# A change to a kernel

A Trainium2 kernel in raw Bass. Each change is traced through the code before it is run; then its result is given, and at the end why.

## The inputs

From the reference program:

~~~python
D_MODEL = 1024
BATCH = 1
SEQ = 256
DEPTH = 2
N_EVEN = (DEPTH + 1) // 2
N_ODD = DEPTH // 2
MLSTM_HEADS = 4
MLSTM_HEAD_DIM = 128
MLSTM_W = MLSTM_HEADS * MLSTM_HEAD_DIM
MLSTM_CHUNK = 128
CONV_K = 4
NSA_HEADS = 8
NSA_GROUPS = 2
NSA_HPG = NSA_HEADS // NSA_GROUPS
NSA_HEAD_DIM = 64
NSA_W = NSA_HEADS * NSA_HEAD_DIM
NSA_KV_W = NSA_GROUPS * NSA_HEAD_DIM
CMP_LEN = 32
CMP_STRIDE = 16
CMP_HIDDEN = 128
SEL_BLOCK = 64
SEL_TOPK = 16
WINDOW = 512
Q_BLOCK = 128
ROPE_THETA = 500000.0
ROPE_DIM = NSA_HEAD_DIM // 4
EVEN_MIX_W = MLSTM_W + NSA_W
MLSTM_SPLITS = (MLSTM_W,) * 5 + (MLSTM_HEADS, MLSTM_HEADS)
NSA_SPLITS = (NSA_W,) + (NSA_KV_W,) * 6 + (3 * NSA_HEADS, NSA_W)
MLSTM_COLS = sum(MLSTM_SPLITS)
NSA_COLS = sum(NSA_SPLITS)
EVEN_IN_COLS = MLSTM_COLS + NSA_COLS
HGRN_HEADS = 8
HGRN_HEAD_DIM = 128
HGRN_W = HGRN_HEADS * HGRN_HEAD_DIM
HGRN_CHUNK = 64
ODD_IN_COLS = 4 * HGRN_W
EPS = 1e-6
NEG = -1e30
DEPTH_2 = 1
N_META = 16
BLOCK = 128
HEAD_DIM = 64
D_FF = 2816
def setup_inputs(seed=0):
    out = dict(first_inputs(seed))
    for name, value in second_inputs(seed + 1).items():
        if name != "x":
            out[name + "_2"] = value
    return out
def setup_inputs(seed=0):
    import zlib
    import numpy as np
    out = dict(_drawn_inputs(seed))
    spreads = {}
    factors = {'mlstm_conv_b': 8.0,
     'mlstm_head_norm': 8.0,
     'nsa_q_norm': 8.0,
     'nsa_k_norm': 8.0,
     'cmp_k_pos': 8.0,
     'cmp_v_pos': 3.322,
     'hgrn_head_norm': 4.989,
     'ffn1_norm_2': 7.26,
     'mix_norm_2': 4.452,
     'rwkv_w_up_2': 4.806,
     'rwkv_k_k_2': 200.0,
     'rwkv_k_a_2': 3.846,
     'rwkv_lnx_w_2': 195.586,
     'rwkv_lnx_b_2': 194.794,
     'ffn2_norm_2': 27.916,
     'final_norm_2': 22.902}
    for name, (base, spread) in spreads.items():
        noise = np.random.default_rng([zlib.crc32(name.encode()), seed]).standard_normal(out[name].shape)
        drawn = base * np.exp(spread * noise) if base else spread * noise
        out[name] = __import__('jax').numpy.asarray(drawn.astype(out[name].dtype))
    for name, factor in factors.items():
        out[name] = (out[name] * factor).astype(out[name].dtype)
    return out
~~~

## The kernel

This version passes the check below. Parts that the changes do not touch are left out, as marked.

~~~python
from contextlib import ExitStack
import numpy as np
import concourse.bass as bass
from concourse import mybir
F32 = mybir.dt.float32
F32R = mybir.dt.float32r
BF16 = mybir.dt.bfloat16
U32 = mybir.dt.uint32
ALU = mybir.AluOpType
ACT = mybir.ActivationFunctionType
AX = mybir.AxisListType
P = 128
# ... lines 13 to 15 left out
TM = 16
# ... lines 17 to 24 left out
LEVELS = (1, 2, 4, 8, 16, 32, 64)
RW_CHUNK = 64
RW_CHUNKS = [(c, min(RW_CHUNK, TT - c)) for c in range(0, TT, RW_CHUNK)]
RW_LEVELS = LEVELS[1:6]
RW_GROUPS = ((0, 8), (8, 8), (16, 1))
# ... lines 30 to 33 left out
GU_UNITS = 2 * FT
DN_UNITS = FT
P_UNITS = 26
# ... lines 37 to 74 left out
G_P = G_F1 + GU_UNITS + KT
# ... lines 76 to 79 left out
MM_BANKS = 4
def chunk_bank(c):
    return (2, 3, 6, 7)[c]
def drained(owner, g):
    return OWNER[:g + 1].count(owner)
# ... lines 85 to 87 left out
    at, out = 0, {}
# ... lines 89 to 98 left out
ROW, NROW = _offsets([("fbias", 4), ("vs", 128), ("vw", 128), ("v", 512), ("iv", 1024)])
# ... lines 100 to 106 left out
def constants():
# ... lines 108 to 111 left out
    row, col = i[:, None], i[None, :]
# ... lines 113 to 119 left out
    def rope(pos):
        half = 8
        inv = (500000.0 ** (-np.arange(half, dtype=np.float32) / np.float32(half))).astype(np.float32)
# ... lines 123 to 159 left out
    part = [m[np.arange(P) % 64][:, :64] for m in lev[:6]]
# ... lines 161 to 164 left out
def pack(i):
# ... lines 166 to 169 left out
    pair = [np.concatenate([r(64) + 64 * j, r(64) + 64 * (4 + j)]) for j in range(4)]
# ... lines 171 to 181 left out
    at = [0]
# ... lines 183 to 204 left out
    rows = np.concatenate([r(512)] + [512 + pair[j] for j in range(4)])
    w_out = f["ev_w_out"][0][rows].reshape(KT, P, KT, P)
    for half in EO_HALVES:
# ... lines 208 to 227 left out
    for half in PO_HALVES:
# ... lines 229 to 240 left out
    for name, key in (("ffn1", "ffn1_norm_2"), ("mix", "mix_norm_2"), ("ffn2", "ffn2_norm_2"), ("final", "final_norm_2"),
                      ("conv_b", "mlstm_conv_b"), ("mnorm", "mlstm_head_norm"), ("hnorm", "hgrn_head_norm"),
                      ("w0", "rwkv_w0_2"), ("a0", "rwkv_a0_2"), ("k_k", "rwkv_k_k_2"), ("k_a", "rwkv_k_a_2"),
                      ("r_k", "rwkv_r_k_2"), ("lnx_w", "rwkv_lnx_w_2"), ("lnx_b", "rwkv_lnx_b_2")):
# ... lines 245 to 264 left out
    row = np.zeros((1, NROW), np.float32)
# ... lines 266 to 279 left out
ONCE = {
# ... lines 281 to 292 left out
    return (0, 1, 2) if b < TM else (0, 1)
def copied_out(lev, bank):
    return bank + 1 + (4 + 2 * (lev - 1) if lev else 0)
def level_count(li, g):
# ... lines 297 to 302 stand in the diff
SUMMED = {"norm0": 7, "norm1": 7, "ffn1": 7, "mix": 5, "ffn2": 7, "final": 5}
def sums_up_to(tag):
    return sum(SUMMED[n] - 1 for n in NORMS[:NORMS.index(tag) + 1])
def used_by(g):
# ... lines 307 to 318 left out
def program(nc, stream, vec_d, row_d, mat_d, cst_d, x_d, out_d):
    with ExitStack() as ctx:
# ... lines 321 to 323 left out
        def S(name):
            for engine, names in ONCE.items():
                if name in names:
                    name = engine + "_once"
            if name not in sems:
                sems[name] = ctx.enter_context(nc.semaphore(name))
            return sems[name]
# ... lines 331 to 341 left out
        own = ExitStack()
# ... lines 343 to 358 left out
        ps = ctx.enter_context(nc.psum_tensor("ps", [P, 8, 512], F32))
        b1 = ExitStack()
        row = sb("row", [P, NROW], at=b1)
# ... lines 362 to 431 left out
        AR = hT[:].rearrange("p (m w) t -> p m w t", w=2)
# ... lines 433 to 446 left out
        rA = sb("rA", [P, 17, 192], at=rw)
        rN0 = sb("rN0", [P, 17, 64], at=rw)
        rGI = sb("rGI", [P, 2, 17, 64], at=rw)
        rN = sb("rN", [P, 2, 17, 64], at=rw)
        rX = sb("rX", [P, 17, 64], at=rw)
        rWA = sb("rWA", [P, 17, P], at=rw)
        rUM = rWA
        tokv = sb("tokv", [P, 17, 64], at=rw)
        tokb = rN[:].rearrange("p w q t -> p (w q t)")[:, 0:2048].rearrange("p (w g) -> p w g", w=2)
# ... lines 456 to 459 left out
        tailA = tail[:, 0:128].rearrange("p (w t) -> p w t", w=2)
        tailB = tail[:, 128:256].rearrange("p (w t) -> p w t", w=2)
        tailV = tail[:, 256:320]
# ... lines 463 to 475 left out
        def C(name, n=P, rows=P):
            at = CST[name]
            return cst[0:rows, at:at + n] if at < CST1 else cst1[0:rows, at - CST1:at - CST1 + n]
        def mid(ap, n):
            return ap.unsqueeze(1).broadcast_to([ap.shape[0], n, ap.shape[-1]])
        def end(ap, n):
            return ap.unsqueeze(2).broadcast_to([ap.shape[0], ap.shape[1], n])
        def in_order(eng, own):
            n = {}
            def step(ins, sem=own):
                key = next((e for e, names in ONCE.items() if sem in names), sem)
                n[key] = n.get(key, 0) + 1
                assert key == sem or once(sem)[1] == n[key], sem
                ins.then_inc(S(sem), 1)
                eng.wait_ge(S(sem), n[key])
# ... lines 491 to 493 left out
        def _(sp):
# ... lines 495 to 500 left out
            sp.dma_start(row[:], row_d.broadcast_to([P, NROW])).then_inc(S("consts_in"), 16)
# ... lines 502 to 517 left out
        def _(pool):
# ... lines 519 to 540 left out
                nc.gpsimd.tensor_tensor(d[:, :, :, 0:b], kv[:, :, :, 0:b], ends, ALU.add).then_inc(S("lev_d"), 1)
                nc.gpsimd.tensor_tensor(d[:, :, :, b:], cv[:, :, :, b:], ends, ALU.subtract).then_inc(S("lev_d"), 1)
            def inverse_starts():
                one = C("istack", 64).unsqueeze(1).broadcast_to([P, 17, 64])
                pool.wait_ge(S("bk_ready"), 2)
# ... lines 546 to 555 stand in the diff
                    nc.gpsimd.tensor_tensor(rN[:, li % 2], rN0[:], m.unsqueeze(1).broadcast_to([P, 17, 64]),
                                            ALU.mult).then_inc(S("r_n"), 1)
            pool.wait_ge(S("w_split"), 2)
            lows(2, U_H + 20)
            pool.wait_ge(S("key_log"), 2)
            for j in range(20, H_UNITS):
                if j in DECAYS_AT:
                    decays(DECAYS_AT[j])
                if j in V_LOWS:
                    pool.wait_ge(S("w_split"), U_H + j)
                    pool.wait_ge(S("w_split_v"), V_LOWS.index(j) + 1)
# ... lines 567 to 575 left out
        def _(pe):
            def mm(out, lhsT, rhs, start=True, stop=True):
                return nc.tensor.matmul(out, lhsT, rhs, start=start, stop=stop, skip_group_check=True)
# ... lines 579 to 585 left out
            def bank(g):
                if g >= MM_BANKS:
                    who = OWNER[g - MM_BANKS]
                    pe.wait_ge(S("drained_" + who), drained(who, g - MM_BANKS))
# ... lines 590 to 742 left out
            def mlstm_front(h):
# ... lines 744 to 749 left out
                one = C("pick", 512, 4)[:, h * P:(h + 1) * P]
# ... lines 751 to 813 left out
            def turned(p, turn):
                t = p if p < 4 else 4 + 2 * (p - 4) + turn
                pe.wait_ge(S("att_p"), p + 1)
                if t:
                    pe.wait_ge(S("att_pt"), t)
                if t <= 2:
                    pe.wait_ge(S("cmp_tc"), t // 2 + 1)
                for n, (kind, st, g) in enumerate(blocks(p, turn)):
                    m = nc.tensor.transpose(ps[:, 6, n * P:(n + 1) * P],
                                            prob[:, p % 2, g, kind * T + st * P:kind * T + (st + 1) * P], C("ident"))
                m.then_inc(S("att_tr"), 1)
# ... lines 825 to 880 left out
            def level(lev):
                b, half = LEVELS[lev - 1], P // 2
# ... lines 883 to 1001 left out
            def stick_logits(m):
                pe.wait_ge(S("drained_a"), drained("a", G_P + 11 + 3 * m))
# ... lines 1004 to 1008 left out
                for lo, hi, k in ((0, 272, 0), (272, 416, 1), (416, 432, 2)):
                    for e in range(2):
                        rows = slice(64 * e, 64 * e + 64)
# ... lines 1012 to 1016 left out
            def stick_values(j, g):
                pe.wait_ge(S("drained_a"), drained("a", g))
# ... lines 1019 to 1042 left out
            def rwkv():
                pe.wait_ge(S("bk_ready"), 2)
                pe.wait_ge(S("sb_out"), 4)
                halves = [slice(64 * i, 64 * i + 64) for i in range(2)]
# ... lines 1047 to 1049 left out
                def bk(a, j, c, w):
                    return BK[halves[a], j, w, 64 * c:64 * c + 64]
                for p in range(2):
                    for j in whole:
                        for e in range(2):
                            for a in range(2):
                                at = p * 256 + j * 64
                                m = mm(ps[halves[e], 6 + a, at:at + 64], ar(a, j, 2 * p + e, 0), bk(a, j, 2 * p + e, 0))
                    m.then_inc(S("r_ab"), 1)
                pe.wait_ge(S("r_tail"), 2)
                for a in range(2):
                    mm(ps[halves[a], 4, 256:320], tailA[halves[a], 0, :], tailB[halves[a], 0, :])
                    for w in range(2):
# ... lines 1063 to 1079 stand in the diff
                        m = nc.tensor.transpose(ps[:, b, j * P:(j + 1) * P], src(j), C("ident"))
                    return m
                def alpha(p):
                    return lambda j: AR[:, j, 0, p * P:(p + 1) * P]
                def value(p):
# ... lines 1085 to 1180 stand in the diff
                    pe.wait_ge(S("r_r"), 1)
                    pe.wait_ge(S("r_y0c"), 1)
                    for a in range(2):
                        mm(ps[halves[a], 0, 0:64], rUM[halves[a], 16, 64:128], rA[halves[a], 16, 0:64])
                        mm(ps[halves[a], 0, 64:128], rUM[halves[a], 16, 0:64], rA[halves[a], 16, 0:64], False, False)
                        m = mm(ps[halves[a], 0, 64:128], tokv[halves[a], 16, :], rA[halves[a], 16, 128:192], False, True)
# ... lines 1187 to 1249 left out
        def _(act):
            step, act_n = in_order(act, "act_step")
            def func(out, in_, f, sem="act_step", **kw):
                step(nc.scalar.activation(out, in_, f, **kw), sem)
            LOG_EXP = "natural_log_exp_and_others"
            EXP_TANH = "exp_and_others"
            def square(tag, k, c0, n):
                if tag in LATE:
                    act.wait_ge(S("resid_x"), LATE.index(tag) * KT + k + 1)
# ... lines 1259 to 1265 left out
            def norm(tag, n):
                act.wait_ge(S("norm_ss"), NORMS.index(tag) + 1)
# ... lines 1268 to 1499 left out
            def logarithms(part):
                gates, keys = [ps[:, 4 + 2 * i:6 + 2 * i, :].rearrange("p a b -> p (a b)") for i in range(2)]
                half = lambda t, i: t[:, 4 * i:4 * i + 4, :].rearrange("p a b -> p (a b)")
# ... lines 1503 to 1536 left out
            def hgrn():
                nc.scalar.preload_act_table_set(LOG_EXP)
                meta_high()
                second = lambda k0, k1: mix_high("mix_x", KT + k0, range(k0, k1), TM, "second")
# ... lines 1541 to 1562 left out
            def ffn(u0, g0, first, c0):
                d0 = drained("v", g0 - 1)
                def gate(it, f4):
                    ahead(u0 + 2 * f4, it)
                    act.wait_ge(S("ffn_gate"), it * 4 + (first + f4 + 1))
                    act.wait_ge(S("drained_v"), it * 8 + (d0 + 2 * f4 + 1 - 8))
# ... lines 1569 to 1576 left out
                act.wait_ge(S("ffn_th"), first + FT)
            def mixer_in():
                def lora():
                    act.wait_ge(S("drained_v"), drained("v", G_P + 1))
# ... lines 1581 to 1610 left out
                for j in range(P_UNITS):
                    act.wait_ge(S("w_used"), used_by(G_P + j))
                    now = ps[:, (G_P + j) % MM_BANKS, 0:TT]
                    if P_RWKV[j] is None:
                        kind, m = P_STICK[j]
                        func(stick[kind][:, m, 0:TT], now, ACT.Copy, "drained_a", scale=0.125 if kind == "q" else 1.0)
                    else:
                        if n_shift == 0:
                            act.wait_ge(S("sb_pad"), 3)
                        if n_shift >= 4:
                            before = [g for g in range(j) if P_RWKV[g] is not None][n_shift - 4]
                            act.wait_ge(S("drained_v"), drained("v", G_P + before))
# ... lines 1623 to 1641 left out
                    if j - 3 in P_Z:
                        m = P_Z[j - 3]
                        act.wait_ge(S("sb_av"), m + 1)
                        func(mixT[:, m, :], ps[:, 7, 0:TT], ACT.Copy, "sb_out")
                    if j in between:
                        between[j]()
# ... lines 1648 to 1673 stand in the diff
                         ps[:, b:b + 2, :].rearrange("p b (h t) -> p b h t", h=4), ACT.Copy, "r_uc")
                act.wait_ge(S("r_u"), 3)
                func(rUM[:, 16, :], ps[:, 7, 0:P], ACT.Copy, "r_uc")
                for p in range(2):
# ... lines 1678 to 1710 left out
        def _(dve):
            step, dve_n = in_order(dve, "dve_step")
            def tt(out, a, b, op, sem="dve_step"):
                step(nc.vector.tensor_tensor(out, a, b, op), sem)
            def ts(out, a, s1, s2, op0, op1=None, sem="dve_step"):
# ... lines 1716 to 1719 left out
            def stt(out, a, s, b, op0, op1, sem="dve_step"):
                step(nc.vector.scalar_tensor_tensor(out=out, in0=a, scalar=s, in1=b, op0=op0, op1=op1), sem)
            def add_square(tag, k, n):
                dve.wait_ge(S("norm_sq"), NORMS.index(tag) * KT + k + 1)
# ... lines 1724 to 1728 left out
            def norm(tag, c0, n, w):
                i = NORMS.index(tag) * KT
                first = tag == "norm0"
# ... lines 1732 to 1737 left out
                dve.wait_ge(S("norm_rstd"), NORMS.index(tag) + 1)
# ... lines 1739 to 1777 left out
            def drain_pair(g, outs, off):
                dve.wait_ge(S("w_used"), used_by(g + 1))
                for j, out in enumerate(outs):
                    src = ps[:, (g + 1) % MM_BANKS, :].rearrange("p (t u n) -> p t u n", t=2, u=2)[:, :, j, :]
# ... lines 1782 to 1877 left out
            def compress():
                dve.wait_ge(*once("dup_done"))
                for kind in range(2):
                    d = ps[:, 5 + kind, :].rearrange("p (g n j two) -> p two j g n", g=2, n=16, two=2)
                    for a in range(2):
                        at = VEC[("kpos", "vpos")[kind]] + 8 * a
                        for e in range(2):
                            rows = slice(64 * e, 64 * e + 64)
# ... lines 1886 to 1961 left out
                            stt(late_tile(m), out, scale, xT[:, m, c0:TT], ALU.mult, ALU.add, "drained_v")
# ... lines 1963 to 2048 left out
                    dve.sem_inc(S("drained_v"), 1)
# ... lines 2050 to 2075 left out
            def banks_of(lev):
                b = LEVELS[lev - 1]
                m = C("hlev", 7 * P)[:, (lev - 1) * P:lev * P].rearrange("p (n m w) -> p n m w", n=1, w=2 * b)[:, :, :, b:]
                for j in range(2):
                    dve.wait_ge(S("lev_s"), copied_out(lev, j))
                    out = hA[:, 4 * j:4 * j + 4].rearrange("p h t (m w) -> p (h t) m w", w=2 * b)[:, :, :, b:]
                    src = ps[:, 4 + j, :].rearrange("p (n m w) -> p n m w", n=8, w=b)
                    step(nc.vector.copy_predicated(out, m.broadcast_to([P, 8, P // (2 * b), b]).bitcast(U32), src), "lev_a")
            def products(lev):
                b = (LEVELS + (P,))[lev - 1]
                view = lambda ap: ap.rearrange("p (n w) -> p n w", w=2 * b)
                o = view(qkl[:, lev % 2, :])
                flat = lambda t: view(t[:].rearrange("p a b -> p (a b)"))
                dve.wait_ge(S("lev_e"), 2 * lev)
                tt(o[:, :, b:], grown(lev), flat(fQ)[:, :, b:], ALU.mult, "lev_qk")
# ... lines 2091 to 2134 left out
            def ffn(u0, g0, first, c0):
                d0 = drained("v", g0 - 1)
                def pair(it, f4, f):
                    half, prod = fhalf[:, c0:TT], ps[:, (g0 + 2 * f4 + 1) % MM_BANKS, 0:TT - c0]
                    gate = ps[:, (g0 + 2 * f4) % MM_BANKS, 0:TT - c0]
                    dve.wait_ge(S("w_used"), it * 8 + (u0 + 2 * f4 + 1))
                    nc.vector.tensor_tensor(gate, gate, rstd[:, 0:TT - c0], ALU.mult).then_inc(S("ffn_gate"), 1)
                    dve.wait_ge(S("ffn_th"), it * 4 + (first + f4 + 1))
                    dve.wait_ge(S("drained_v"), it * 8 + (d0 + 2 * f4))
                    nc.vector.scalar_tensor_tensor(out=half, in0=fth[:, f4, c0:TT], scalar=1.0,
                                                   in1=gate, op0=ALU.add,
                                                   op1=ALU.mult).then_inc(S("drained_v"), 1)
                    dve.wait_ge(S("drained_v"), it * 8 + (d0 + 2 * f4 + 1))
                    dve.wait_ge(S("w_used"), it * 8 + (u0 + 2 * f4 + 2))
                    nc.vector.tensor_tensor(prod, half, prod, ALU.mult).then_inc(S("ffn_act"), 1)
                    dve.wait_ge(S("ffn_act"), it * 4 + (first + f4 + 1))
                    nc.vector.tensor_copy(fH[:, f, c0:TT], prod).then_inc(S("ffn_hi"), 1)
                    dve.wait_ge(S("ffn_hi"), it * 4 + (first + f4 + 1))
                    nc.vector.tensor_tensor(fL[:, f, c0:TT], prod, fH[:, f, c0:TT].bitcast(F32),
                                            ALU.subtract).then_inc(S("drained_v"), 1)
                    dve.wait_ge(S("drained_v"), it * 8 + (d0 + 2 * f4 + 2))
# ... lines 2156 to 2160 left out
                dve.wait_ge(S("drained_v"), d0 + GU_UNITS)
                dve_n["drained_v"] += GU_UNITS
                residual("mix" if first == 0 else "final", g0 + GU_UNITS, c0, 0.25)
            def mixer_in():
                k = pr[:, 4:8, 1:1 + TT]
                flat = lambda t: t[:].rearrange("p a b -> p (a b)")
                def raw_keys():
                    for j in range(4):
                        ts(pK[:, j, :], k[:, j, :], V("k_k", j), None, ALU.mult, sem="kk_raw" if j == 3 else "dve_step")
# ... lines 2170 to 2196 left out
                def alpha():
                    dve.wait_ge(*once("e_cx"))
                    stt(AR[:, :, 0, :], pK[:], -1.0, pD[:], ALU.mult, ALU.mult)
# ... lines 2200 to 2214 left out
                for j in range(P_UNITS):
                    i = P_RWKV[j]
                    if i is not None:
                        dve.wait_ge(S("shift"), n_shift + 1)
                        stt(pr[:, i, 1:1 + TT], ps[:, (G_P + j) % MM_BANKS, 0:TT], V("nmu", i), pS[:, n_shift % 4, 0:TT],
                            ALU.mult, ALU.add, "drained_v")
# ... lines 2221 to 2229 left out
            def rwkv():
                def late(li):
                    if li < 4:
                        if li == 0:
                            dve.wait_ge(S("sb_out"), 4)
                        mix_split(li, TM)
                        now = pK[:, li, TM:TT]
                        ts(now, pr[:, li, 1 + TM:1 + TT], V("r_k", li), None, ALU.mult)
                        tt(now, now, pr[:, 4 + li, 1 + TM:1 + TT], ALU.mult, "bonus_in" if li == 3 else "dve_step")
                    else:
                        dve.wait_ge(*once("g_th"))
                        ts(pr[:, 13, 1:1 + TT], pr[:, 13, 1:1 + TT], 0.5, 0.5, ALU.mult, ALU.add, "g_in")
# ... lines 2242 to 2273 stand in the diff
                tt(state[:, 1], quarter(chunk_bank(0), 256), decay(0), ALU.mult, "r_state")
# ... lines 2275 to 2280 stand in the diff
                        at = 128 * p + 64 * e
                        tt(rR[:, :, at:at + 64], quarter(4 * p + e, 0), AR[:, :, 1, at:at + 64], ALU.add, "r_r" if e else "dve_step")
                def next_state(c):
                    dve.wait_ge(S("r_s"), c)
                    tt(state[:, (c + 1) % 2], quarter(chunk_bank(c), 256), decay(c), ALU.mult, "r_state")
# ... lines 2286 to 2342 left out
~~~

## The check

Each version is built for the chip and then run in the instruction-level simulator with its race detector on. The run must end, and the outputs must be finite and agree with the reference within bounds. A version can fail by a data race, a semaphore race, a deadlock, NaN or inf, wrong values, a read of memory that it has not written, or a refusal by the build. The simulator fills memory that was never written with NaN and refuses most reads of bytes that still belong to an earlier tile.

## Change 1, to the kernel above

~~~diff
--- before.py
+++ after.py
@@ -297,6 +297,44 @@
     return sum(len(groups_at(b)) for b in RW_LEVELS[:li]) + g + 1
 def last_level(g):
     return max(li for li, b in enumerate(RW_LEVELS) if g in groups_at(b))
+def crossed(q, li):
+    return q < 16 and li >= 1 and (li + q) % 4 >= 2
+def nth(q, alike):
+    return [p for p in range(8 * (q // 8), 8 * (q // 8) + 8) if alike(p) == alike(q)].index(q)
+def in_class(q, li):
+    return nth(q, lambda p: crossed(p, li))
+def in_move(q, li):
+    own = nth(q, lambda p: (crossed(p, li), crossed(p, li + 1)))
+    return own + (2 if crossed(q, li) else 0)
+FIRST_BANKS = ((1, 3), (4, 5))
+def at_x(e, q, li):
+    if q == 16 or li == 0:
+        return e, q, (7, 0) if q == 16 else (2 * (q // 8), 64 * (q % 8))
+    g, k = q // 8, in_class(q, li)
+    return 1 - e if crossed(q, li) else e, 8 * g + 4 * e + k, (2 * g + e, 64 * k)
+def at_g0(e, q, li):
+    if q == 16 or li <= 0:
+        return e, q, (7, 64) if q == 16 else (2 * (q // 8), 64 * (q % 8))
+    g, k, r = q // 8, in_class(q, li), at_x(e, q, li)[0]
+    return e, 8 * g + 4 * r + k, (2 * g + r, 64 * k)
+def at_g1(e, q, li):
+    if q == 16 or li < 0:
+        return e, q, (7, 128)
+    g, k, r = q // 8, in_move(q, li), at_x(e, q, li)[0]
+    place = (FIRST_BANKS[g][r], 64 * k) if li == 0 else (2 * g + r, 256 + 64 * k)
+    return 1 - e if crossed(q, li + 1) else e, 8 * g + 4 * r + k, place
+def turned_count(li, g):
+    return 2 * li + g + 1
+def problems(g, li):
+    if g == 2:
+        return [(e, 16) for e in range(2)]
+    own = range(8 * g, 8 * g + 8)
+    if li == 0:
+        order = sorted(own, key=lambda q: crossed(q, 1))
+        return [(e, q) for q in order for e in range(2)]
+    stays = sorted([q for q in own if not crossed(q, li)], key=lambda q: crossed(q, li + 1))
+    goes = sorted([q for q in own if crossed(q, li)], key=lambda q: crossed(q, li + 1))
+    return [x for a, b in zip(stays, goes) for x in ((0, a), (0, b), (1, b), (1, a))]
 NORMS = ("norm0", "norm1", "ffn1", "mix", "ffn2", "final")
 LATE = ("norm1", "ffn1", "ffn2")
 TINY = 2e-38
@@ -546,10 +584,16 @@
                 pool.wait_ge(S("sb_out"), 4)
                 for i in range(2):
                     nc.gpsimd.tensor_copy(rGI[:, i], one).then_inc(S("r_fill"), 1)
+                def masked(p):
+                    rows = rA[:, 8 * p:8 * p + 8, :]
+                    pool.wait_ge(S("r_raw"), 2 * p + 2)
+                    nc.gpsimd.tensor_tensor(rows, rows, mid(C("rwmask", 192), 8), ALU.mult).then_inc(S("r_mask"), 1)
                 for li in range(5):
                     if li == 0:
                         pool.wait_ge(S("r_n0"), 2)
                         pool.wait_ge(S("r_n0t"), 1)
+                    if li in (2, 4):
+                        masked(li // 2 - 1)
                     if li >= 2:
                         pool.wait_ge(S("r_x"), level_count(li - 2, len(groups_at(RW_LEVELS[li - 2])) - 1))
                     m = C("rlev", 6 * 64)[:, (li + 1) * 64:(li + 2) * 64]
@@ -1063,17 +1107,14 @@
                         m = mm(ps[halves[a], 4, w * 128:w * 128 + 128], tailB[halves[a], w, :],
                                tailA[halves[a], :, :].rearrange("p w t -> p (w t)"))
                 m.then_inc(S("r_mats"), 1)
-                pe.wait_ge(S("drained_v"), drained("v", G_P + P_UNITS - 1))
-                for i, (p, a) in enumerate(((0, 0), (0, 1), (1, 0), (1, 1))):
-                    b = (0, 2, 4, 0)[i]
-                    if i >= 2:
-                        pe.wait_ge(S("r_mask"), i - 1)
+                def mats(p):
                     for j in whole:
                         for w in range(2):
                             for e in range(2):
-                                c, at = 2 * p + e, (j % 2) * 256 + w * 128
-                                m = mm(ps[halves[e], b + j // 2, at:at + 128].rearrange("p (w t) -> p w t", w=2), bk(a, j, c, w),
-                                       AR[halves[a], j, :, 64 * c:64 * c + 64])
+                                for a in range(2):
+                                    c, at = 2 * p + e, (j % 2) * 256 + w * 128
+                                    m = mm(ps[halves[e], 4 * p + 2 * a + j // 2, at:at + 128].rearrange("p (w t) -> p w t", w=2),
+                                           bk(a, j, c, w), AR[halves[a], j, :, 64 * c:64 * c + 64])
                     m.then_inc(S("r_mats"), 1)
                 def turned(b, src):
                     for j in whole:
@@ -1085,96 +1126,131 @@
                     return lambda j: pr[:, 8 + j, 1 + p * P:1 + (p + 1) * P]
                 def key(p, w):
                     return lambda j: BK[:, j, w, p * P:(p + 1) * P]
-                pe.wait_ge(S("r_mask"), 3)
-                turned(3, alpha(0)).then_inc(S("r_tok"), 1)
-                pe.wait_ge(S("r_mask"), 4)
-                turned(5, value(0)).then_inc(S("r_tok"), 1)
-                turned(4, alpha(1)).then_inc(S("r_tok"), 1)
-                pe.wait_ge(S("r_n0"), 2)
-                turned(6, value(1)).then_inc(S("r_tok"), 1)
-                for a in range(2):
-                    mm(ps[halves[a], 7, 0:64], tailA[halves[a], 0, :], C("istack", 64)[halves[a], :])
-                    m = mm(ps[halves[a], 7, 64:128], tailV[halves[a], :], C("istack", 64)[halves[a], :])
-                m.then_inc(S("r_tok"), 1)
                 heads = [(q, 2 * (q % 4) + q // 4) for q in range(8)]
-                for g, b in ((0, 3), (1, 4)):
-                    pe.wait_ge(S("r_mask"), 2 * g + 3)
+                def products(li, g):
+                    pe.wait_ge(S("r_n"), li + 1)
+                    if li == 0:
+                        pe.wait_ge(S("r_first"), (2, 5, 3)[g])
+                    else:
+                        pe.wait_ge(S("r_g"), level_count(li - 1, g))
+                        if g < 2:
+                            pe.wait_ge(S("r_g1"), turned_count(li - 1, g))
+                    for e, q in problems(g, li):
+                        half, _, (b, at) = at_x(e, q, li)
+                        m = mm(ps[halves[half], b, at:at + 64], rN[halves[e], li % 2, q, :],
+                               rGI[halves[e], 0, at_g0(e, q, li - 1)[1], :])
+                    m.then_inc(S("r_x"), 1)
+                def grown_inverses(li, g):
+                    pe.wait_ge(S("r_xc"), level_count(li, g))
+                    if li == 0:
+                        pe.wait_ge(S("r_i"), (3, 4, 5)[g])
+                    for i in range(2 if li != last_level(g) else 1):
+                        for e, q in problems(g, li):
+                            row, slot, _ = at_x(e, q, li)
+                            x, inv = rX[halves[row], slot, :], rGI[halves[row], 1, at_g1(e, q, li - 1)[1], :]
+                            half, _, (b, at) = (at_g0, at_g1)[i](e, q, li)
+                            m = mm(ps[halves[half], b, at:at + 64], x if i else inv, inv if i else x)
+                    m.then_inc(S("r_d"), 1)
+                def first_values(g, b):
+                    pe.wait_ge(S("r_mask"), g + 1)
                     pe.wait_ge(S("r_tokc"), (2, 4)[g])
                     for q, h in heads:
                         for e in range(2):
                             m = mm(ps[halves[e], b, h * 64:h * 64 + 64], rA[halves[e], 8 * g + q, 64:128], tokv[halves[e], 8 * g + h, :])
                     m.then_inc(S("r_w"), 1)
-                pe.wait_ge(S("r_tokc"), 5)
-                for a in range(2):
-                    m = mm(ps[halves[a], 5, 0:64], rA[halves[a], 16, 64:128], tokv[halves[a], 16, :])
-                m.then_inc(S("r_w"), 1)
-                for li, b in enumerate(RW_LEVELS):
-                    pe.wait_ge(S("r_n"), li + 1)
+                pe.wait_ge(S("drained_v"), drained("v", G_P + P_UNITS - 1))
+                mats(0)
+                turned(5, alpha(0)).then_inc(S("r_tok"), 1)
+                pe.wait_ge(S("r_raw"), 1)
+                products(0, 0)
+                pe.wait_ge(S("r_maskt"), 1)
+                pe.wait_ge(S("r_tokc"), 1)
+                pe.wait_ge(S("r_i"), 4)
+                mats(1)
+                pe.wait_ge(S("r_raw"), 2)
+                grown_inverses(0, 0)
+                products(0, 1)
+                pe.wait_ge(S("r_raw"), 4)
+                products(0, 2)
+                grown_inverses(0, 1)
+                grown_inverses(0, 2)
+                for li, b in enumerate(RW_LEVELS[1:], 1):
                     for g in groups_at(b):
-                        if li:
-                            pe.wait_ge(S("r_g"), level_count(li - 1, g))
-                        else:
-                            pe.wait_ge(S("r_i"), g + 1)
-                        q0, n = RW_GROUPS[g]
-                        for q in range(n):
-                            for e in range(2):
-                                m = mm(ps[halves[e], (0, 1, 7)[g], q * 64:q * 64 + 64], rN[halves[e], li % 2, q0 + q, :],
-                                       rGI[halves[e], 0, q0 + q, :])
-                        m.then_inc(S("r_x"), 1)
+                        products(li, g)
+                    if li == 1:
+                        turned(6, value(0)).then_inc(S("r_tok"), 1)
+                    elif li < 4:
+                        pe.wait_ge(S("r_tokc"), li)
+                        turned(6, (alpha, value)[li - 2](1)).then_inc(S("r_tok"), 1)
+                    else:
+                        pe.wait_ge(S("r_tokc"), 5)
+                        first_values(0, 6)
+                    if li == 3:
+                        for a in range(2):
+                            mm(ps[halves[a], 7, 0:64], tailA[halves[a], 0, :], C("istack", 64)[halves[a], :])
+                            m = mm(ps[halves[a], 7, 64:128], tailV[halves[a], :], C("istack", 64)[halves[a], :])
+                        m.then_inc(S("r_tok"), 1)
                     for g in groups_at(b):
-                        pe.wait_ge(S("r_xc"), level_count(li, g))
-                        q0, n = RW_GROUPS[g]
-                        for i in range(2 if li != last_level(g) else 1):
-                            for q in range(n):
-                                for e in range(2):
-                                    out = ps[halves[e], 7, 64 + 64 * i:128 + 64 * i] if g == 2 else \
-                                        ps[halves[e], 2 + 2 * g + i, q * 64:q * 64 + 64]
-                                    x, inv = rX[halves[e], q0 + q, :], rGI[halves[e], 1, q0 + q, :]
-                                    m = mm(out, x, inv) if i else mm(out, inv, x)
-                        m.then_inc(S("r_d"), 1)
+                        grown_inverses(li, g)
+                        if li == 4 and g == 0:
+                            first_values(1, 7)
+                            pe.wait_ge(S("r_tokc"), 5)
+                            pe.wait_ge(S("r_maskt"), 1)
+                            for a in range(2):
+                                m = mm(ps[halves[a], 5, 256:320], rA[halves[a], 16, 64:128], tokv[halves[a], 16, :])
+                            m.then_inc(S("r_w"), 1)
+                pe.wait_ge(S("r_wc"), 1)
                 turned(6, key(0, 0)).then_inc(S("r_tok"), 1)
                 pe.wait_ge(S("r_wc"), 3)
                 for g, b in ((0, 0), (1, 4)):
-                    pe.wait_ge(S("r_g"), level_count(last_level(g), g))
+                    pe.wait_ge(S("r_g"), level_count(4, g))
+                    pe.wait_ge(S("r_g1"), turned_count(4, g))
                     if g == 1:
                         turned(2, key(0, 1)).then_inc(S("r_tok"), 1)
                         turned(3, key(1, 0)).then_inc(S("r_tok"), 1)
                     for q, h in heads:
                         for e in range(2):
-                            m = mm(ps[halves[e], b + h // 4, (h % 4) * P:(h % 4 + 1) * P], rGI[halves[e], 0, 8 * g + q, :],
-                                   rWA[halves[e], 8 * g + h, :])
+                            m = mm(ps[halves[e], b + h // 4, (h % 4) * P:(h % 4 + 1) * P],
+                                   rGI[halves[e], 0, at_g0(e, 8 * g + q, 4)[1], :], rWA[halves[e], 8 * g + h, :])
                     m.then_inc(S("r_u"), 1)
                 for a in range(2):
                     m = mm(ps[halves[a], 7, 0:P], rGI[halves[a], 0, 16, :], rWA[halves[a], 16, :])
                 m.then_inc(S("r_u"), 1)
                 pe.wait_ge(S("r_tokb"), 1)
                 turned(6, key(1, 1)).then_inc(S("r_tok"), 1)
-                for c in range(4):
-                    p, e = c // 2, c % 2
-                    if e == 0:
-                        pe.wait_ge(S("r_tokb"), (3, 4)[p])
-                        pe.wait_ge(S("r_uc"), (1, 3)[p])
-                    b = chunk_bank(c)
+                for p in range(2):
+                    pe.wait_ge(S("r_tokb"), (3, 4)[p])
+                    pe.wait_ge(S("r_uc"), (1, 3)[p])
                     for j in whole:
-                        for a in range(2):
-                            hh, h = slice((2 * j + a) * 64, (2 * j + a) * 64 + 64), 8 * p + 2 * j + a
-                            k0, k1 = [tokb[halves[e], w, p * 512:(p + 1) * 512][:, hh] for w in range(2)]
-                            if c:
-                                mm(ps[halves[a], b, j * 64:j * 64 + 64], rUM[halves[e], h, 64:128], k0, j == 0, True)
-                            o = ps[halves[a], b, 256 + j * 64:256 + j * 64 + 64]
-                            mm(o, k0, rUM[halves[e], h, 0:64], j == 0 and not c, False)
-                            m = mm(o, k1, tokv[halves[e], h, :], False, True)
-                    m.then_inc(S("r_phi"), 1)
+                        for part in range(3):
+                            for a in range(2):
+                                for e in range(2):
+                                    c = 2 * p + e
+                                    b, h = chunk_bank(c), 8 * p + 2 * j + a
+                                    k0, k1 = [tokb[halves[e], w, p * 512 + (2 * j + a) * 64:p * 512 + (2 * j + a) * 64 + 64] for w in range(2)]
+                                    o = ps[halves[a], b, 256 + j * 64:256 + j * 64 + 64]
+                                    if part == 0 and c:
+                                        mm(ps[halves[a], b, j * 64:j * 64 + 64], rUM[halves[e], h, 64:128], k0, j == 0, True)
+                                    elif part == 1:
+                                        mm(o, k0, rUM[halves[e], h, 0:64], j == 0 and not c, False)
+                                    elif part == 2:
+                                        m = mm(o, k1, tokv[halves[e], h, :], False, True)
+                                        if j == 3 and a == 1:
+                                            m.then_inc(S("r_phi"), 1)
                 def outputs(p):
                     pe.wait_ge(S("r_uc"), p + 1)
                     for j in whole:
-                        for e in range(2):
+                        for part in range(3):
                             for a in range(2):
-                                h, q, b = 8 * p + 2 * j + a, 8 * p + 4 * a + j, 4 * p + e
-                                mm(ps[halves[a], b, j * 64:j * 64 + 64], rUM[halves[e], h, 64:128], rA[halves[e], q, 0:64], j == 0, True)
-                                o = ps[halves[a], b, 256 + j * 64:256 + j * 64 + 64]
-                                mm(o, rUM[halves[e], h, 0:64], rA[halves[e], q, 0:64], False, False)
-                                m = mm(o, tokv[halves[e], h, :], rA[halves[e], q, 128:192], False, True)
+                                for e in range(2):
+                                    h, q, b = 8 * p + 2 * j + a, 8 * p + 4 * a + j, 4 * p + e
+                                    o = ps[halves[a], b, 256 + j * 64:256 + j * 64 + 64]
+                                    if part == 0:
+                                        mm(ps[halves[a], b, j * 64:j * 64 + 64], rUM[halves[e], h, 64:128], rA[halves[e], q, 0:64], j == 0, True)
+                                    elif part == 1:
+                                        mm(o, rUM[halves[e], h, 0:64], rA[halves[e], q, 0:64], False, False)
+                                    else:
+                                        m = mm(o, tokv[halves[e], h, :], rA[halves[e], q, 128:192], False, True)
                     m.then_inc(S("r_y0"), 1)
                 def tail_outputs():
                     pe.wait_ge(S("r_uc"), 3)
@@ -1648,26 +1724,50 @@
             def rwkv():
                 pair = lambda p: slice(8 * p, 8 * p + 8)
                 by_head = lambda b: ps[:, b, :].rearrange("p (h j) -> p h j", j=64)
-                for p in range(2):
-                    act.wait_ge(S("r_ab"), 2)
-                    func(rN0[:, pair(p), :], ps[:, 6:8, p * 256:(p + 1) * 256].rearrange("p a (j t) -> p a j t", j=4), ACT.Copy, "r_n0")
-                for i, (out, b) in enumerate(((rWA[:, pair(0), 64:128], 3), (tokv[:, pair(0), :], 5),
-                                              (rWA[:, pair(1), 64:128], 4), (tokv[:, pair(1), :], 6))):
+                act.wait_ge(S("r_ab"), 2)
+                for a in range(2):
+                    func(rN0[:, 0:16, :].rearrange("p (p2 a2 j) t -> p a2 p2 (j t)", p2=2, a2=2)[:, a],
+                         ps[:, 6 + a, :].rearrange("p (p2 w) -> p p2 w", p2=2), ACT.Copy, "r_n0")
+                def raw(i):
+                    act.wait_ge(S("r_first"), (1, 2, 4, 5)[i])
+                    src = ps[:, 2 * i:2 * i + 2, :].rearrange("p b (j w) -> p (b j) w", w=256)
+                    func(rA[:, 4 * i:4 * i + 4, :], src[:, :, 64:256], ACT.Copy, "r_raw")
+                def turned(i):
+                    out, b = ((rWA[:, pair(0), 64:128], 5), (tokv[:, pair(0), :], 6), (rWA[:, pair(1), 64:128], 6), (tokv[:, pair(1), :], 6))[i]
                     act.wait_ge(S("r_tok"), i + 1)
                     func(out, by_head(b), ACT.Copy, "r_tokc")
-                act.wait_ge(S("r_tok"), 5)
-                func(rWA[:, 16, 64:128], ps[:, 7, 0:64], ACT.Copy)
-                func(tokv[:, 16, :], ps[:, 7, 64:128], ACT.Copy, "r_tokc")
-                for g, b in ((0, 3), (1, 4)):
-                    act.wait_ge(S("r_w"), g + 1)
-                    func(rWA[:, pair(g), 0:64], by_head(b), ACT.Copy, "r_wc")
-                act.wait_ge(S("r_w"), 3)
-                func(rWA[:, 16, 0:64], ps[:, 5, 0:64], ACT.Copy, "r_wc")
+                def inverse(li, g):
+                    act.wait_ge(S("r_d"), level_count(li, g))
+                    n = 1 if li == last_level(g) else 2
+                    if g == 2:
+                        func(rGI[:, 0:n, 16, :], ps[:, 7, 64:64 + 64 * n].rearrange("p (i t) -> p i t", i=n), ACT.Copy, "r_g")
+                    elif li == 0:
+                        func(rGI[:, 0, 8 * g:8 * g + 8, :], by_head(2 * g), ACT.Copy, "r_g")
+                    else:
+                        func(rGI[:, 0:n, 8 * g:8 * g + 4, :].rearrange("p i q t -> p i (q t)"),
+                             ps[:, 2 * g, 0:256 * n].rearrange("p (i t) -> p i t", i=n), ACT.Copy, "r_g")
+                raw(0)
+                turned(0)
+                raw(1)
+                raw(2)
+                raw(3)
                 for li, b in enumerate(RW_LEVELS):
+                    if 1 <= li < 4:
+                        turned(li)
+                    if li == 3:
+                        act.wait_ge(S("r_tok"), 5)
+                        func(rWA[:, 16, 64:128], ps[:, 7, 0:64], ACT.Copy)
+                        func(tokv[:, 16, :], ps[:, 7, 64:128], ACT.Copy, "r_tokc")
+                    if li == 4:
+                        act.wait_ge(S("r_w"), 1)
+                        func(rWA[:, pair(0), 0:64], by_head(6), ACT.Copy, "r_wc")
                     for g in groups_at(b):
-                        q0, n = RW_GROUPS[g]
-                        act.wait_ge(S("r_x"), level_count(li, g))
-                        func(rX[:, q0:q0 + n, :], ps[:, (0, 1, 7)[g], 0:64 * n].rearrange("p (q t) -> p q t", q=n), ACT.Copy, "r_xc")
+                        inverse(li, g)
+                        if li == 4 and g == 0:
+                            act.wait_ge(S("r_w"), 2)
+                            func(rWA[:, pair(1), 0:64], by_head(7), ACT.Copy, "r_wc")
+                            act.wait_ge(S("r_w"), 3)
+                            func(rWA[:, 16, 0:64], ps[:, 5, 256:320], ACT.Copy, "r_wc")
                 for g, b in ((0, 0), (1, 4)):
                     act.wait_ge(S("r_u"), g + 1)
                     func(rUM[:, pair(g), :].rearrange("p (b h) t -> p b h t", b=2),
@@ -2242,32 +2342,63 @@
                 step(nc.vector.tensor_copy(tailV[:].rearrange("p (j t) -> p j t", j=4), pr[:, 8:12, 1 + 256:1 + TT]))
                 first = C("rlevt", 64).bitcast(U32)
                 second = C("rlev", 6 * 64)[:, 0:64].bitcast(U32)
-                dve.wait_ge(S("r_fill"), 2)
                 dve.wait_ge(S("r_mats"), 1)
                 step(nc.vector.tensor_copy(rN0[:, 16, :], ps[:, 4, 256:320]), "r_n0t")
-                step(nc.vector.copy_predicated(rGI[:, 0, 16, :], first, ps[:, 4, 0:64]))
-                tt(rA[:, 16, :], ps[:, 4, 64:256], C("rwtail", 192), ALU.mult, "r_mask")
-                for i, (q0, b) in enumerate(((0, 0), (4, 2), (8, 4), (12, 0))):
-                    dve.wait_ge(S("r_mats"), i + 2)
-                    src = ps[:, b:b + 2, :].rearrange("p b (j w) -> p (b j) w", w=256)
-                    step(nc.vector.copy_predicated(rGI[:, 0, q0:q0 + 4, :], mid(first, 4), src[:, :, 0:64]))
-                    tt(rA[:, q0:q0 + 4, :], src[:, :, 64:256], mid(C("rwmask", 192), 4), ALU.mult, "r_mask")
-                for g, (q0, n) in enumerate(RW_GROUPS):
-                    if g < 2:
-                        dve.wait_ge(S("r_n0"), g + 1)
-                    step(nc.vector.copy_predicated(rGI[:, 1, q0:q0 + n, :], mid(second, n), rN0[:, q0:q0 + n, :]), "r_i")
-                for li, b in enumerate(RW_LEVELS):
+                dve.wait_ge(S("r_fill"), 2)
+                dve.wait_ge(S("r_ab"), 2)
+                for a in range(2):
+                    dve.wait_ge(S("r_n0"), a + 1)
+                    for p in range(2):
+                        step(nc.vector.copy_predicated(rGI[:, 1, 8 * p + 4 * a:8 * p + 4 * a + 4, :], mid(second, 4),
+                                                       ps[:, 6 + a, p * 256:(p + 1) * 256].rearrange("p (j t) -> p j t", j=4)), "r_i")
+                def first_inverses(p):
+                    dve.wait_ge(S("r_mats"), p + 2)
+                    for q0 in (8 * p, 8 * p + 4):
+                        src = ps[:, q0 // 2:q0 // 2 + 2, :].rearrange("p b (j w) -> p (b j) w", w=256)
+                        step(nc.vector.copy_predicated(rGI[:, 0, q0:q0 + 4, :], mid(first, 4), src[:, :, 0:64]), "r_first")
+                def grown_rows(li, g):
+                    one = C("istack", 64)
+                    dve.wait_ge(S("r_x"), level_count(li, g))
+                    if g == 2:
+                        tt(rX[:, 16, :], ps[:, 7, 0:64], one, ALU.add, "r_xc")
+                    elif li == 0:
+                        tt(rX[:, 8 * g:8 * g + 8, :], ps[:, 2 * g, :].rearrange("p (q t) -> p q t", t=64), mid(one, 8), ALU.add, "r_xc")
+                    else:
+                        tt(rX[:, 8 * g:8 * g + 8, :].rearrange("p (r q) t -> p r q t", r=2),
+                           ps[:, 2 * g:2 * g + 2, 0:256].rearrange("p r (q t) -> p r q t", t=64),
+                           one.unsqueeze(1).unsqueeze(1).broadcast_to([P, 2, 4, 64]), ALU.add, "r_xc")
+                def turned_inverse(li, g):
+                    dve.wait_ge(S("r_d"), level_count(li, g))
+                    n = 1 if li == last_level(g) else 2
+                    if li == 0:
+                        for r, b in enumerate(FIRST_BANKS[g]):
+                            step(nc.vector.tensor_copy(rGI[:, 1, 8 * g + 4 * r:8 * g + 4 * r + 4, :].rearrange("p q t -> p (q t)"),
+                                                       ps[:, b, 0:256]), "r_g1" if r else "dve_step")
+                    else:
+                        step(nc.vector.tensor_copy(rGI[:, 0:n, 8 * g + 4:8 * g + 8, :].rearrange("p i q t -> p i (q t)"),
+                                                   ps[:, 2 * g + 1, 0:256 * n].rearrange("p (i t) -> p i t", i=n)), "r_g1")
+                first_inverses(0)
+                step(nc.vector.copy_predicated(rGI[:, 0, 16, :], first, ps[:, 4, 0:64]), "r_first")
+                step(nc.vector.copy_predicated(rGI[:, 1, 16, :], second, ps[:, 4, 256:320]), "r_i")
+                tt(rA[:, 16, :], ps[:, 4, 64:256], C("rwtail", 192), ALU.mult, "r_maskt")
+                grown_rows(0, 0)
+                first_inverses(1)
+                turned_inverse(0, 0)
+                for g in (1, 2):
+                    grown_rows(0, g)
+                turned_inverse(0, 1)
+                for li, b in enumerate(RW_LEVELS[1:], 1):
                     for g in groups_at(b):
-                        q0, n = RW_GROUPS[g]
-                        dve.wait_ge(S("r_d"), level_count(li, g))
-                        k = 2 if li != last_level(g) else 1
-                        src = ps[:, 7, 64:64 + 64 * k].rearrange("p (i q t) -> p i q t", i=k, q=1) if g == 2 else \
-                            ps[:, 2 + 2 * g:2 + 2 * g + k, :].rearrange("p i (q t) -> p i q t", t=64)
-                        tt(rGI[:, 0:k, q0:q0 + n, :], rGI[:, 0:k, q0:q0 + n, :], src, ALU.add, "r_g")
-                    late(li)
+                        grown_rows(li, g)
+                    for g in range(2):
+                        turned_inverse(li, g)
+                late(0)
+                late(1)
                 for i, (p, w, b) in enumerate(((0, 0, 6), (0, 1, 2), (1, 0, 3), (1, 1, 6))):
                     dve.wait_ge(S("r_tok"), 6 + i)
                     step(nc.vector.tensor_copy(tokb[:, w, p * 512:(p + 1) * 512], ps[:, b, :]), "r_tokb")
+                    if i in (0, 2):
+                        late(2 + i // 2)
                 quarter = lambda b, at, n=64: ps[:, b, at:at + 4 * n].rearrange("p (q i) -> p q i", q=4)
                 decay = lambda c: end(eL[:, :, c], 64)
                 dve.wait_ge(S("r_phi"), 1)
@@ -2275,6 +2406,7 @@
                 for c in range(1, 4):
                     dve.wait_ge(S("r_phi"), c + 1)
                     tt(phi[:, c - 1], quarter(chunk_bank(c), 0), mid(C("istack", 64), 4), ALU.add, "r_phic")
+                late(4)
                 def queries(p):
                     dve.wait_ge(S("r_y0"), p + 1)
                     for e in range(2):
~~~

### Trace

1. Hunks in order.
   - Helpers `crossed`, `nth`, `in_class`, `in_move`, `at_x`, `at_g0`, `at_g1`, `turned_count`, `problems`: partition half, slot and bank of each inverse problem.
   - Pool: `masked(p)` multiplies `rA` rows, waits `r_raw`, increments `r_mask`.
   - PE: `mats(p)` in banks 4p to 4p+3; new `products`, `grown_inverses`, `first_values`; token transposes move to banks 5 and 6 inside the level loop; tail tokens (bank 7) move to `li == 3`; state and output loops reordered by row tile.
   - ACT: copies `rN0`, raw `rA`, tokens, the `r_g` half of the inverses, and `r_wc`.
   - DVE: predicated copies counted by `r_first` and `r_i`, `grown_rows` (`r_xc`), `turned_inverse` (`r_g1`), moved `late` calls.

2. Does the slot mapping agree between writer and reader? For li>=1, `at_x` gives bank `2*g+e`, column `64*k`, slot `8*g+4*e+k`. `crossed` picks four of each eight q, so k runs 0 to 3. `grown_rows` copies banks 2g and 2g+1, columns 0:256, to slots 8g+4r+k. `at_g1` at li=0 uses `FIRST_BANKS[g][r]` with four values of k. Later, two problems per (crossed now, crossed next) pair plus `2 if crossed` fill k=0..3. Its half is `1 - e if crossed(q, li + 1)`, exactly the `row` of the next `at_x`. The mapping agrees.

3. Can two row tiles meet in one bank and quadrant? The Trainium skill's PSUM page says TensorE writes from different row tiles to one bank and quadrant collide. In `products`, the row tile is e and the bank is `2*g + e` for li>=1. In `grown_inverses` the row tile is `row`, and the bank is `2*g + r` with the same value. At li=0 the `at_x` and `at_g0` outputs keep half e, so the quadrants differ, and `at_g1` has a bank per r. `mats` has bank `4*p+2*a+...` for row a; `r_phi` and `outputs` have a bank per e. All are separated.

4. Are the opening counts right? DVE increments `r_i` four times in the order slots 0-3, 8-11, 4-7, 12-15, then slot 16. PE waits `(3, 4, 5)[g]`, which covers each group. `r_first` is 2 after pair 0, 3 after slot 16, 5 after pair 1; `(2, 5, 3)[g]` matches. ACT `raw` waits 1, 2, 4, 5, so DVE has left each bank pair before ACT reads it. `r_mats` reaches 1 with the tail, 2 with `mats(0)`, 3 with `mats(1)`, matching `p + 2`.

5. Do the first levels deadlock? `mats(1)` needs `r_maskt` 1, `r_tokc` 1 and `r_i` 4. DVE issues the mask before `grown_rows(0, 0)`, and that needs only `products(0, 0)`, which PE issued earlier. `first_inverses(1)` then meets `r_mats` 3. `products(0, 1)` needs `r_first` 5, available before DVE blocks in `turned_inverse(0, 0)`, whose `r_d` 1 PE has already issued. ACT reaches `raw(3)` without needing level 0. No cycle appears.

6. Pool: `masked(0)` waits `r_raw` 2 and `masked(1)` waits 4, and `first_values` waits `r_mask` g+1. The operands are SBUF only, so Pool's lack of PSUM access is not met. The raw writers are complete first.

7. Bank 6 in the loop: `raw(3)` has left it by `r_raw` 4. At li=1 value(0) is transposed there. At li=2 PE waits `r_tokc` 2 and at li=3 `r_tokc` 3, each following the preceding ACT read. `first_values(0, 6)` waits 5, after ACT has drained the value(1) tokens. This reuse is covered.

8. Bank 7: who uses columns 64:128 last before the tail tokens? Group 2 runs at b=2, 4, 8, that is li=0, 1, 2, by `return (0, 1, 2) if b < TM else (0, 1)` with TM=16. At li=2, `grown_inverses(2, 2)` writes `at_g0`'s place `(7, 64)` and brings `r_d` to `level_count(2, 2)` = 3+3+2+1 = 9. ACT `inverse(2, 2)` waits `r_d` 9, reads `ps[:, 7, 64:128]` and raises `r_g` from 8 to 9.

9. Does PE wait for `r_g` 9 before writing bank 7 again? At li=3 the groups are only (0, 1). `products(3, 0)` waits `r_g` `level_count(2, 0)` = 7 and `r_g1` 5. `products(3, 1)` waits `r_g` 8 and `r_g1` 6. Then come `pe.wait_ge(S("r_tokc"), li)` = 3, the four transposes to bank 6, and at once `mm(ps[halves[a], 7, 0:64], ...)` and `mm(ps[halves[a], 7, 64:128], ...)`, with no wait between.

10. Could `r_tokc` 3 supply the order? ACT at li=2 runs `turned(2)` first, making `r_tokc` 3, and only afterwards `inverse(2, 0)`, `inverse(2, 1)`, `inverse(2, 2)`. It therefore precedes the read. `r_tokc` 4 would come after it, but PE first waits for 5 at li=4.

11. Could another engine carry it? `r_n` 4 comes from Pool, which at li=3 waits `r_x` `level_count(1, 2)` = 6; that says nothing about ACT's later copy. `r_g1` comes from DVE, whose `turned_inverse` and `grown_rows` wait `r_d` and `r_x`, not `r_g`. `r_xc` 9 orders only DVE's read of columns 0:64. `r_d` 9 tells ACT it may read, not PE that the read has ended. The PE write of 64:128 and the ACT read of it remain unordered, as do all accesses of bank 7 at that point.

12. Remaining banks, briefly. `first_values(1, 7)` comes after `r_tokc` 5. The tail product in bank 5, columns 256:320, follows the level-0 `r_g1`. The final `r_u` writes to banks 0, 1, 4, 5 follow `r_wc` 3 and the last `r_g`/`r_g1`. The key transposes to banks 2 and 3 follow group 1's last inverse. `tokb` aliases `rN`, whose last reader, `products(4, 1)`, precedes `r_tok` 6. These are ordered.

13. Forecast: the unordered pair in bank 7 is present in the code on every schedule, since PE has observed only `r_g` 8 when it writes columns 64:128 that ACT reads before raising `r_g` to 9. Timing may let the copy finish first, during `products(3, 1)` and four transposes, but no semaphore says so. A race detector should report it before any value goes wrong. The expected failure is a data race.

Verdict before the run: it fails with a data race (chance of passing: 12 in 100).

### Result

The version failed with a data race.

~~~text
PsumBankConflict: PSUM bank conflict (core 0): PE WRITE(ps) and the earlier Activation READ(ps) both use PSUM bank 7, partitions 0-31, and nothing orders them: the earlier instruction is Activation instruction #593 and engine PE is only synchronized with Activation instructions through #592.
Prior Instruction I-10365 : ACT Activation wait:S[r_d]>=9 out=[dt.float32@rGI_set+1024:[[2176, 128], [1, 64]]] in=[dt.float32@ps_set+3648:[[4096, 128], [1, 64]], 0, 1, 0] func=ActivationFunctionType.Copy  update:S[r_g]++1
Current Instruction I-6779 :  PE Matmult out=[dt.float32@ps_set+3584:[[4096, 64], [1, 64]]] in=[dt.float32@cst_set+1472:[[1536, 64], [1, 64]], dt.float32@pT_set:[[1088, 64], [1, 64]]] start_tensor_calc=True stop_tensor_calc=True tile_size=(64, 64) tile_position=(0, 0) 
~~~

## Trying a fix

Step 9 found this fault. Activation #593 is the `ps` bank 7 read waiting `r_d` 9; PE is synchronized only through #592, which raised `r_g` to 8. The Matmult is the first tail-token write. It needs `r_g` 9, `level_count(2, 2)`, after `products(3, 1)`.

~~~diff
--- before.py
+++ after.py
@@ -1187,4 +1187,5 @@
                         first_values(0, 6)
                     if li == 3:
+                        pe.wait_ge(S("r_g"), level_count(2, 2))
                         for a in range(2):
                             mm(ps[halves[a], 7, 0:64], tailA[halves[a], 0, :], C("istack", 64)[halves[a], :])
~~~

The wait orders the ACT read before both bank 7 writes, and `r_xc` 9 already covers the DVE read. ACT can reach `r_g` 9 from `r_d` 9, which PE issued at li=2, so no cycle arises. The other printed bank reuses recount as ordered. The main risk is a second fault that this stop hid, in the later reordered loops, the moved `late` calls or the left-out lines. Chance of passing: 82 in 100.

The patched version passed the check.

The run confirms that the added wait for `r_g` 9 removes the reported conflict and that no second fault stops the check; the patched version was not run on a chip. The patch cures the fault. It gives up the overlap of that ACT copy in `inverse(2, 2)` with the tail-token matmuls and with what PE issues after them, such as `grown_inverses(3, 0)`. The same wait ahead of the li=3 transposes to bank 6 would also order the pair, but would hold those back too.

## Why change 1 failed

The deciding rule is the bank conflict: a shared bank and quadrant are enough, whatever the columns, and the next matmul overwrites the very columns being read. The Trainium skill's PSUM page says a TensorE write meeting a ScalarE read in one bank and quadrant raises `PSUM_COLLISION` and mostly returns wrong data, so a chip would be harmed when they overlap (not run). Before the change these matmuls stood ahead of the level loop, before group 2 used the bank.

The trace in hindsight. Step 9 decided it, and its 7, 8 and 9 recount correctly. Step 11 is false in "as do all accesses of bank 7 at that point". DVE's read of columns 0:64 is ordered, since `grown_inverses(2, 2)` waits for `r_xc` `level_count(2, 2)` = 9. Step 5 is false in "ACT reaches `raw(3)` without needing level 0": `raw(2)` and `raw(3)` wait for `r_first` 4 and 5, which DVE raises only after `grown_rows(0, 0)` has waited for `products(0, 0)`; there is still no cycle, since PE issues `products(0, 0)` before `mats(1)`. Step 1 is loose: `turned(5, alpha(0))` stands ahead of the level loop, and only the bank 6 token transposes are inside it. Step 11 names the write of 64:128; the message reports the write from column 0 first, found through the shared bank. The "four transposes" of step 9 rest on `whole`, which is left out.

To carry over. When a write to a PSUM bank moves into a loop whose groups drop out at different levels, check that a wait covers the last read by the group that has dropped out. Count reads of other columns of that bank in the same quadrants too.
